# A change to a kernel

A Trainium2 kernel in raw Bass. Each change is traced through the code before it is run; then its result is given, and at the end why.

## The inputs

From the reference program:

~~~python
D_MODEL = 1024
BATCH = 1
SEQ = 256
DEPTH = 2
PLE_DIM = 256
N_EVEN = (DEPTH + 1) // 2
N_ODD = DEPTH // 2
DA_HEADS = 4
DA_HEAD_DIM = 64
DA_V_DIM = 2 * DA_HEAD_DIM
DA_QK_WIDTH = DA_HEADS * 2 * DA_HEAD_DIM
DA_WIDTH = DA_HEADS * DA_V_DIM
ROPE_THETA = 500000.0
ROT_DIM = DA_HEAD_DIM // 4
Q_BLOCK = 128
SC_WIDTH = 512
SC_WIDTH_CONV = 3
EVEN_IN_WIDTH = 3 * DA_QK_WIDTH // 2 * 2 // 2 * 0 + DA_QK_WIDTH * 2 + DA_WIDTH + 3 * SC_WIDTH
GM_WIDTH = D_MODEL
GM_GROUPS = 8
GM_GROUP_CH = GM_WIDTH // GM_GROUPS
GM_CHUNK = 128
D_FF = 2816
N_EXPERTS = 8
TOP_K = 2
MOE_BLOCK = 256
RMS_EPS = 1e-6
LN_EPS = 1e-5
HEAD_DIM = 64
D_MIX = D_MODEL
N_MIXERS = 4
N_GROUP_HEADS = D_MIX // (N_MIXERS * HEAD_DIM)
QB = 128
NEG = -1e30
TINY = 1e-30
BIG = 1e9
SWA_HEADS = N_GROUP_HEADS
SWA_KV_HEADS = 2
SWA_WINDOW = 128
MLA_HEADS = N_GROUP_HEADS
MLA_Q_RANK = 3 * D_MODEL // 16
MLA_KV_RANK = D_MODEL // 8
MLA_NOPE = 64
MLA_ROPE = 32
MLA_V = 64
ROPE_THETA_2 = 10000.0
NSA_CMP_LEN = 32
def setup_inputs(seed=0):
    out = dict(first_inputs(seed))
    for name, value in second_inputs(seed + 1).items():
        if name != "x":
            out[name + "_2"] = value
    return out
def setup_inputs(seed=0):
    import zlib
    import numpy as np
    out = dict(_drawn_inputs(seed))
    spreads = {}
    factors = {'ln_ple': 3.44,
     'c_ln_b': 4.944,
     'norm_mix_g_2': 8.0,
     'norm_mlp_g_2': 4.542,
     'b_ada_2': 2.674,
     'swa_sinks_2': 28.112,
     'mla_q_norm_g_2': 8.0,
     'mla_kv_norm_g_2': 8.0,
     'nsa_cmp_pos_k_2': 8.0,
     'nsa_cmp_pos_v_2': 31.15,
     'nsa_cmp_k_w1_2': 4.334,
     'nsa_cmp_k_w2_2': 4.198,
     'final_norm_g_2': 8.293}
    for name, (base, spread) in spreads.items():
        noise = np.random.default_rng([zlib.crc32(name.encode()), seed]).standard_normal(out[name].shape)
        drawn = base * np.exp(spread * noise) if base else spread * noise
        out[name] = jnp.asarray(drawn.astype(out[name].dtype))
    for name, factor in factors.items():
        out[name] = (out[name] * factor).astype(out[name].dtype)
    return out
~~~

## The kernel

This version passes the check below. Parts that the changes do not touch are left out, as marked.

~~~python
import math
from contextlib import ExitStack
import numpy as np
import concourse.bass as bass
from concourse import mybir
F32 = mybir.dt.float32
F32R = mybir.dt.float32r
I32 = mybir.dt.int32
U32 = mybir.dt.uint32
ALU = mybir.AluOpType
ACT = mybir.ActivationFunctionType
AX = mybir.AxisListType
P = 128
D = 1024
S = 256
KT = D // P
QB = S // P
BANK = 512
# ... lines 19 to 21 left out
PAIRS = 3
MOE_PAIRS = 4
F1 = 2816
NE = 8
# ... lines 26 to 52 left out
W_CIN = W_PLE0 + 5
W_COUT = W_CIN + 8
# ... lines 55 to 88 left out
def buffers_of_halves():
    moe = range(2 * W_MOE, 2 * W_PLE1)
    buffer = [(m - moe.start) % MOE_PAIRS if m in moe else m % PAIRS for m in range(2 * SLOTS)]
    held, before = {}, []
    for m, b in enumerate(buffer):
        before.append(held.get(b, -1))
        held[b] = m
    return buffer, before
# ... lines 97 to 117 left out
for _n, _w in [("gain", 80), ("subln", 1), ("conv", 12), ("invf", 1), ("bs", 8), ("router", 64),
               ("iota", 8), ("c", 8), ("bada", 64), ("mlag", 6), ("pos", 64), ("nsac", 2 * NCMP), ("ident", P),
               ("qscale", 6), ("cmpw2", 2 * 192), ("before", P), ("slot", 2 * P), ("rot0", P), ("rotm", P), ("cosm", S), ("sinm", S),
               ("alibi", 2 * S), ("causal", 2 * S), ("window", 2 * S), ("ple", 4 * S)]:
    COLS[_n] = (_at, _at + _w)
    _at += _w
# ... lines 124 to 130 stand in the diff
SCALED_AT = {k: 3 * i for i, k in enumerate(k for k in range(10) if k not in RAW)}
ROOTS_AT = {2: 5, 3: 7, 5: 12}
NORMS = ["mix0", "ffn0", "ple0", "mix1", "ffn1", "ple1", "b0mix", "b0mlp", "b1mix", "b1mlp"]
def attention_groups(block_layer):
    if block_layer is None:
# ... lines 136 to 149 left out
def build(nc, a, out):
    stream, consts, pos, c_in_row, lam_in, ln_rows, w_s, sinks, bada_rows, fin_row, x_in = (
        a[n] for n in ("stream", "consts", "pos", "c", "lam", "ln_rows", "w_s", "sinks", "bada_rows", "fin_row", "x"))
    with ExitStack() as ctx:
        def sb(name, shape, dt=F32):
            return ctx.enter_context(nc.sbuf_tensor(name, shape, dt))
        def sem(name):
            return ctx.enter_context(nc.semaphore(name))
        ps = ctx.enter_context(nc.psum_tensor("ps", [P, 8, BANK], F32))
        ring = sb("ring", [P, RING, SLOT])
        w_hi = sb("w_hi", [P, PAIRS, HALF], F32R)
        w_lo = sb("w_lo", [P, PAIRS, HALF], F32R)
        x_hi = sb("x_hi", [P, KT, S], F32R)
        x_lo = sb("x_lo", [P, KT, S], F32R)
        h_hi = sb("h_hi", [P, 2, BANK], F32R)
        h_lo = sb("h_lo", [P, 2, BANK], F32R)
        resid = sb("resid", [P, QB, D])
        xT = sb("xT", [P, KT, S])
# ... lines 168 to 172 left out
        ones = sb("ones", [P, P])
        stat = sb("stat", [P, 16])
# ... lines 175 to 189 left out
        top = sb("top", [P, QB, 8])
        topi = sb("topi", [P, QB, 8], U32)
        route = sb("route", [P, QB, 4, 8])
        logit = sb("logit", [P, QB, 8])
        member = sb("member", [P, QB, NE])
        place = sb("place", [P, QB, NE + 1])
# ... lines 196 to 200 left out
        most = sb("most", [P, 8])
# ... lines 202 to 206 left out
        def col(name, a=0, n=None):
            lo, hi = COLS[name]
            return con[:, lo + a:(lo + a + n if n is not None else hi)]
        ident = col("ident")
# ... lines 211 to 216 left out
        v_rows = arena[:, 2048:4096].rearrange("p (b n) -> p b n", b=QB)
# ... lines 218 to 249 left out
        y_hi = nc.alloc_sbuf_tensor_at("y_hi", [P, D], F32R, offset=top_at)
        y_lo = nc.alloc_sbuf_tensor_at("y_lo", [P, D], F32R, offset=top_at + 4 * D)
        y_slots = nc.alloc_sbuf_tensor_at("y_slots", [P, D], F32, offset=top_at)
        x_store = nc.dram_tensor("x_store", (NE * P, D), F32, kind="Internal").ap()
        y_store = nc.dram_tensor("y_store", ((NE - 1) * P, D), F32, kind="Internal").ap()
        pickT = h_hi[:, 0, 256:512]
        probT = nc.alloc_sbuf_tensor_at("probT", [P, 2, 8, P], F32, offset=top_at)
        scratch = xT[:, :, :].rearrange("p k s -> p (k s)")
        blk = scratch[:, 1024:1536].rearrange("p (v l n) -> p v l n", v=2, n=16)
        def half_buffer(m):
            b = BUFFER[m]
            return (w_hi[:, b, :], w_lo[:, b, :]) if b < PAIRS else (w_hi3[:, :], w_lo3[:, :])
        def bank(b, n=1):
# ... lines 263 to 276 left out
        consts_made = sem("consts_made")
        root_asked = sem("root_asked")
        root_ready = sem("root_ready")
        rows_scaled = sem("rows_scaled")
        rowsT_ready = sem("rowsT_ready")
# ... lines 282 to 287 stand in the diff
        out_ready = sem("out_ready")
        squared = sem("squared")
        normed = sem("normed")
        projT_kept = sem("projT_kept")
        vrows_kept = sem("vrows_kept")
# ... lines 293 to 318 left out
        resid_ready = sem("resid_ready")
# ... lines 320 to 328 left out
        logits_ready = sem("logits_ready")
        route_asked = sem("route_asked")
        route_exp = sem("route_exp")
# ... lines 332 to 384 left out
        dve_step = sem("dve_step")
# ... lines 386 to 400 left out
        def bc(ap, n):
            return ap.unsqueeze(2).broadcast_to([ap.shape[0], ap.shape[1], n])
# ... lines 403 to 406 left out
        def _(sp):
            sp.dma_start(resid[:, :, :], x_in.rearrange("(b p) n -> p b n", p=P)).then_inc(resid_in, 16)
# ... lines 409 to 429 left out
        def _(pe):
# ... lines 431 to 437 left out
            unsplit = [None]
            def keep_warm(n, b):
                for _ in range(n):
                    pe.matmul(ps[:, b, :], x_hi[:, 6, 0:P], x_lo[:, 4:6, :].rearrange("p a s -> p (a s)"),
                              start=True, stop=True)
            def rowsT(k):
                def turn(t, f):
                    at = ps[:, 4 + f // 2, (f % 2) * S + t * P:(f % 2) * S + (t + 1) * P]
                    c = slice(f * P, (f + 1) * P)
                    return pe.transpose(at, (resid if k == 6 or k in RAW else rows)[:, t, c], ident)
                def scaled(n):
                    if k in RAW:
# ... lines 450 to 456 stand in the diff
                    turn(0, f)
                scaled(2)
                for f in range(KT):
                    if f == 4:
                        if k in RAW:
                            scaled(3)
                        for late in range(4, KT):
                            turn(0, late)
                        if k not in RAW:
                            scaled(3)
# ... lines 467 to 474 stand in the diff
                    if k == KT - 1:
                        unsplit[0] = None
            def feature_tile(m, b, i):
                w = half_slot(m, KT)
                for k in range(KT):
                    x_tile(k)
                    last = product(ps[:, b, i * S:(i + 1) * S], [v[:, k, :] for v in w],
                                   (x_hi[:, k, :], x_lo[:, k, :]), k == 0, k == KT - 1)
# ... lines 483 to 496 left out
            def row_part(w, t, lhs, b0, start, stop):
                for h in range(2):
                    row_end[0] = product(ps[:, b0 + 2 * t + h, :], [v[:, t * P:(t + 1) * P] for v in lhs],
                                            [v[:, 0, h * BANK:(h + 1) * BANK] for v in w], start, stop)
# ... lines 501 to 717 left out
            def gated_transposes(t):
                pe.wait_ge(gated, t + 1)
                for half in range(2):
                    for i in range(4):
                        f = 4 * half + i
                        last = pe.transpose(ps[:, 2 * t + half, i * P:(i + 1) * P], rows[:, t, f * P:(f + 1) * P], ident)
                    last.then_inc(catT_ready, 1)
            u0, c0 = 2 * (W_CIN + 4), 2 * W_COUT
# ... lines 726 to 729 left out
            for t in range(QB):
                for k in range(5, KT):
                    if t == 0:
                        w.append(half_slot(u0 + k, 1))
                    if (t, k) == (1, KT - 1):
                        gated_transposes(0)
                    row_part(w[k - 5], t, (x_hi[:, k, :], x_lo[:, k, :]), 4, False, k == KT - 1)
# ... lines 737 to 749 left out
                    if (t, k) == (0, 2):
                        gated_transposes(1)
                    row_part(w[k], t, (x_hi[:, k, :], x_lo[:, k, :]), 4, k == 0, False)
                    if t == 1:
                        row_end[0].then_inc(half_done, 1)
# ... lines 755 to 775 stand in the diff
                for half_ in range(2):
                    for i in range(4):
                        f = 4 * half_ + i
                        for t in range(QB):
                            last = pe.matmul(ps[:, 6 + half_, i * P:(i + 1) * P], rows[:, t, f * P:(f + 1) * P],
                                             sel[:, t, :], start=t == 0, stop=t == 1)
                    last.then_inc(w.gather_ready, 1)
            def turn_slots(e):
                pe.wait_ge(x_slots_in, 16 * e)
                for half_ in range(2):
                    for i in range(4):
                        f = 4 * half_ + i
                        last = pe.transpose(ps[:, 6 + half_, i * P:(i + 1) * P], x_slots[:, f * P:(f + 1) * P], ident)
                    last.then_inc(moe.gather_ready, 1)
            def moe_up(m, k0, s, c0):
                w = half_slot(m, 2)
                for i in range(2):
                    k = k0 + i
                    last = product(ps[:, s % 2, :], [v[:, k, c0:c0 + P] for v in (x_hi, x_lo)],
                                   [v[:, i, :] for v in w], k == 0, k == KT - 1)
                last.then_inc(half_done, 1)
            def moe_turn(s):
                pe.wait_ge(moe.hid_ready, s + 1)
                for i in range(2):
                    c = 256 * (s % 2) + i * P
                    last = pe.transpose(ps[:, 2, c:c + P], hid_rows[:, s % 2, i * P:(i + 1) * P], ident)
# ... lines 802 to 1107 left out
        def _(dve):
            steps = [0]
            def link(ins):
                steps[0] += 1
                ins.then_inc(dve_step, 1)
                dve.wait_ge(dve_step, steps[0])
# ... lines 1114 to 1136 left out
            def split_to(m_end):
                for m in range(split_at[0], min(m_end, split_end[0])):
                    if m % 2 == 0:
                        for slot in ada_before(m // 2):
                            fold(slot)
                    dve.wait_ge(hi_ready, m + 1)
                    a = m % 2 * HALF
                    hi, lo = half_buffer(m)
                    q = PLACE["work", m // 2]
                    dve.tensor_tensor(lo, ring[:, q % RING, a:a + HALF], hi.bitcast(F32), ALU.subtract)\
                        .then_inc(lo_ready, 1)
                    split_at[0] = m + 1
# ... lines 1149 to 1155 left out
            def root(src, n, scale, eps):
                dve.tensor_scalar(stat[:, 0:n], src, scale, eps, ALU.mult, ALU.add).then_inc(root_asked, 1)
                roots[0] += 1
                dve.wait_ge(root_ready, roots[0])
# ... lines 1160 to 1162 left out
            def ask_root(k, t):
                if k == 6:
                    sum_of_squares(6, 2 * t + 2)
                    m, q = stat[:, 2 * t:2 * t + 1], stat[:, 2 * t + 1:2 * t + 2]
                    dve.tensor_scalar(m, stat[:, 8 + 2 * t:9 + 2 * t], 1.0 / D, RMS_EPS, ALU.mult, ALU.add)
                    link(dve.tensor_scalar(q, stat[:, 9 + 2 * t:10 + 2 * t], 1.0 / D, None, ALU.mult))
                    ins = dve.scalar_tensor_tensor(out=q, in0=m, scalar=RMS_EPS, in1=q, op0=ALU.mult, op1=ALU.add)
                elif t == 0:
                    if SQUARES[k] == 2:
                        link(dve.tensor_tensor_reduce(out=rows[:, 0, :], in0=resid[:, 0, :], in1=resid[:, 0, :],
                                                      scale=1.0, scalar=0.0, op0=ALU.mult, op1=ALU.add,
                                                      accum_out=stat[:, 8:9]))
                    else:
                        sum_of_squares(k, 1)
                    ins = dve.tensor_scalar(stat[:, 0:1], stat[:, 8:9], 1.0 / D, RMS_EPS, ALU.mult, ALU.add)
                else:
                    sum_of_squares(k, SQUARES[k] - 1)
                    link(dve.tensor_scalar(stat[:, 1:2], stat[:, 9:10], 1.0 / D, RMS_EPS, ALU.mult, ALU.add))
                    sum_of_squares(k, SQUARES[k])
                    ins = dve.scalar_tensor_tensor(out=stat[:, 1:2], in0=stat[:, 10:11], scalar=1.0 / D,
                                                   in1=stat[:, 1:2], op0=ALU.mult, op1=ALU.add)
                ins.then_inc(root_asked, 1)
                roots[0] += 1
                asked[t] = roots[0]
            asked = [0, 0]
            def scale(k, t):
                dve.wait_ge(root_ready, asked[t])
                if k == 10:
                    dve.scalar_tensor_tensor(out=rows[:, t, :], in0=resid[:, t, :], scalar=stat[:, t:t + 1],
                                             in1=ln_g, op0=ALU.mult, op1=ALU.mult).then_inc(out_ready, 1)
                else:
                    r = stat[:, 2 * t + 1:2 * t + 2] if k == 6 else stat[:, t:t + 1]
                    src, dst = (rows, resid) if k == 6 else (resid, rows)
                    if k == 4:
                        dve.wait_ge(moe_gain_in, 16)
                        for c in (slice(0, BANK), slice(BANK, D)):
                            ins = dve.scalar_tensor_tensor(out=rows[:, t, c], in0=resid[:, t, c], scalar=r,
                                                           in1=moe_gain[:, c], op0=ALU.mult, op1=ALU.mult)
                            if (t, c.start) != (0, 0):
                                ins.then_inc(rows_scaled, 1)
                        return
                    for c in [slice(0, D)] if t == 0 else [slice(0, BANK), slice(BANK, D)]:
                        dve.tensor_scalar(dst[:, t, c], src[:, t, c], r, None, ALU.mult).then_inc(rows_scaled, 1)
            def norm(k, gain, shift=None, next_half=None, before=None, between=None, early=False):
                if not early and k not in RAW:
                    ask_root(k, 1)
                if before is not None:
                    before()
                if next_half is not None:
                    split_to(next_half)
                if k not in RAW:
                    scale(k, 1)
                if next_half is not None:
# ... lines 1216 to 1227 stand in the diff
                                      shift[:, f:f + 1], ALU.mult, ALU.add).then_inc(gained, 1)
                turns = {0: (0, 1), 2: (4,), 3: (5,)} if shift is not None else {}
                for f in range(KT):
                    for ahead_ in turns.get(f, ()):
                        modulate(ahead_)
                    dve.wait_ge(normed_hi, KT * NORM_AT[k] + (f + 1 if shift is not None else f // 2 * 2 + 2))
                    hi = x_hi[:, f, :].bitcast(F32)
                    if shift is not None:
                        if f in OWN_TILES:
                            dve.wait_ge(gained, GAINED_AT[k] + OWN_TILES.index(f) + 1)
                        else:
                            dve.wait_ge(modulated, 4 * (k - 6) + ACT_TILES.index(f) + 1)
                        ins = dve.tensor_tensor(x_lo[:, f, :], xT[:, f, :], hi, ALU.subtract)
                    else:
                        ins = dve.scalar_tensor_tensor(out=x_lo[:, f, :], in0=ps[:, 4 + f // 2, (f % 2) * S:(f % 2 + 1) * S],
                                                       scalar=gain[:, f:f + 1], in1=hi, op0=ALU.mult, op1=ALU.subtract)
                    ins.then_inc(normed, 1)
            def gain(k):
                return col("gain", 8 * k, 8)
            branches = [0]
            def add_branch(k, end, gate=None, first_half=0, b0=4):
                split_to(2 * end)
                branches[0] += 1
                for t in range(QB):
# ... lines 1252 to 1256 left out
                    if gate is not None:
                        link(dve.tensor_tensor(rows[:, t, :], src, gate, ALU.mult))
                        src = rows[:, t, :]
                    soon = gate is None or first_half
                    if t == 0:
# ... lines 1262 to 1275 stand in the diff
                ask_root(k, 1)
            def attention_parts(layer):
                groups = attention_groups(layer)
                base = GROUP_BASE[0 if layer is None else layer + 1]
                def soften(i):
# ... lines 1281 to 1293 left out
                    if kind in ("diff", "mla"):
                        table = col("causal", qb * S, kw)
                    else:
                        table = {"swa": col("window", qb * S, kw), "nsac": col("nsac", qb * NCMP, NCMP)}\
                            .get(kind, col("alibi", qb * S, kw))
                    for u in range(4):
                        o = head_of(kind, u)
                        slope = SLOPES[{"swa": 0, "moba": 2}.get(kind, 1) + 3 * o]
                        scale = {"mla": 96.0 ** -0.5, "diff": 0.125}.get(kind, slope)
# ... lines 1303 to 1375 left out
            def keep_gated(t):
                for half in range(2):
                    dve.wait_ge(catT_hi, 2 + 2 * t + half + 1)
                    at = slice(None), slice(4 * half, 4 * half + 4), slice(t * P, (t + 1) * P)
                    dve.tensor_tensor(x_lo[at], ps[:, 2 * t + half, :].rearrange("p (f s) -> p f s", f=4),
                                      x_hi[at].bitcast(F32), ALU.subtract).then_inc(catT_kept, 1)
            def keep_cat(count, before, gain=None):
                for n in range(count):
                    dve.wait_ge(catT_hi, before + n + 1)
# ... lines 1385 to 1394 left out
            def first_heads(before):
                for t in range(QB):
                    dve.wait_ge(catT_hi, before + t + 1)
                    hi, lo = (v.rearrange("p (a b) s -> p a b s", b=2)[:, 0:4:3, :, t * P:(t + 1) * P]
                              for v in (x_hi, x_lo))
                    dve.tensor_tensor(lo, ps[:, t, :].rearrange("p (a b s) -> p a b s", a=2, b=2), hi.bitcast(F32),
                                      ALU.subtract).then_inc(catT_kept, 1)
            def two_heads(f0, b, before):
                dve.wait_ge(catT_hi, before + 1)
                hi, lo = (v[:, f0:f0 + 2, :].rearrange("p f (t s) -> p t f s", t=2) for v in (x_hi, x_lo))
                dve.tensor_tensor(lo, ps[:, b, :].rearrange("p (t f s) -> p t f s", t=2, f=2), hi.bitcast(F32),
                                  ALU.subtract).then_inc(catT_kept, 1)
# ... lines 1407 to 1411 left out
            def scale_columns(l, i):
                dve.wait_ge(ada_taken, 2 * l + i + 1)
                dve.scalar_tensor_tensor(out=modg[:, i, :], in0=ada[:, 16 * i + 8:16 * i + 16], scalar=1.0,
                                         in1=gain(6 + 2 * l + i), op0=ALU.add, op1=ALU.mult).then_inc(modg_ready, 1)
                dve.wait_ge(modg_ready, 2 * l + i + 1)
            dve.memset(ones[:, :], 1.0).then_inc(consts_made, 1)
# ... lines 1418 to 1515 left out
            dve.tensor_scalar(stat[:, 0:8], stat[:, 8:16], 1.0 / P, RMS_EPS, ALU.mult, ALU.add).then_inc(root_asked, 1)
            roots[0] += 1
            split_to(reach(2 * (W_BCH + 4) + 1))
            dve.wait_ge(root_ready, roots[0])
# ... lines 1520 to 1538 left out
            def split_ple(layer):
                split(h_hi[:, 0, :], h_lo[:, 0, :], col("ple", 2 * S * layer, 2 * S)).then_inc(ple_split, 1)
# ... lines 1541 to 1544 left out
            def ple(layer, k, last=None):
# ... lines 1546 to 1548 left out
                for t in range(QB):
# ... lines 1550 to 1553 left out
                    for half in range(2):
# ... lines 1555 to 1558 left out
                        ins.then_inc(resid_ready, 1)
                        if last is not None and half == 1:
                            dve.wait_ge(resid_ready, 4 * (k - 1) + 2 * t + 2)
# ... lines 1562 to 1576 left out
            for t in range(QB):
                dve.wait_ge(gelu_done, 2 * t + 2)
                for half in range(2):
                    ins = dve.bn_stats(bn[:, t, half, :], v_rows[:, t, half * BANK:(half + 1) * BANK])
                link(ins)
                link(dve.bn_aggr(mv[:, t, :], bn[:, t].rearrange("p a b -> p (a b)")))
                link(dve.tensor_copy(stat[:, 8 + t:9 + t], mv[:, t, 1:2]))
            dve.tensor_scalar(stat[:, 4:6], stat[:, 8:10], 1.0, LN_EPS, ALU.mult, ALU.add).then_inc(root_asked, 1)
            roots[0] += 1
            split_to(reach(u0 + 1))
            dve.wait_ge(root_ready, roots[0])
            dve.wait_ge(ln_in, 16 * 3)
            for t in range(QB):
                split_to(reach(u0 + 2 * t + 1))
                link(dve.tensor_scalar(v_rows[:, t, :], v_rows[:, t, :], mv[:, t, 0:1], stat[:, 4 + t:5 + t],
                                       ALU.subtract, ALU.mult))
                link(dve.tensor_tensor(v_rows[:, t, :], v_rows[:, t, :], ln_g, ALU.mult))
                split_to(reach(u0 + 2 * t + 2))
                dve.tensor_tensor(v_rows[:, t, :], v_rows[:, t, :], ln_b, ALU.add).then_inc(vn_ready, 1)
            split_to(reach(u0 + 5))
            for t in range(QB):
                for half in range(2):
                    dve.wait_ge(gelu_done, 4 + 2 * t + half + 1)
                    dve.wait_ge(spatial_ready, 2 * t + half + 1)
                    for i in range(4):
                        g = 4 * half + i
                        ins = dve.scalar_tensor_tensor(out=rows[:, t, g * P:(g + 1) * P],
                                                       in0=ps[:, 2 * t + half, i * P:(i + 1) * P],
                                                       scalar=col("bs", g, 1), in1=u_rows[:, t, g * P:(g + 1) * P],
                                                       op0=ALU.add, op1=ALU.mult)
                ins.then_inc(gated, 1)
                split_to(reach(u0 + 6 + 2 * t))
# ... lines 1609 to 1626 stand in the diff
            link(dve.reciprocal(prob[3], prob[2]))
            dve.tensor_tensor(prob[4], prob[1], prob[3], ALU.mult)
            for t in range(QB):
                for n in range(2):
                    ins = dve.tensor_scalar(route[:, t, 2 + n, :], col("iota"), route[:, t, 0, n:n + 1],
                                            None, ALU.is_equal)
            link(ins)
            link(dve.tensor_tensor(member[:, :, :], route[:, :, 2, :], route[:, :, 3, :], ALU.add))
            for t in range(QB):
                for n in range(2):
                    dve.tensor_copy(chosen[:, t, n, :], route[:, t, 2 + n, :])
                    ins = dve.tensor_scalar(route[:, t, 2 + n, :], route[:, t, 2 + n, :], route[:, t, 1, 3 + n:4 + n],
                                            None, ALU.mult)
# ... lines 1640 to 1651 stand in the diff
            dve.wait_ge(routed, 1)
            def select(w, n):
                rank = col("slot", w.chunk * P, P)
                e = slice(n, n + 1) if isinstance(n, int) else bass.ds(n, 1)
                for t in range(QB):
                    pl = place[:, t, e]
# ... lines 1658 to 1661 left out
            def take(w, counts, c0=0):
                for h in range(2):
                    dve.wait_ge(w.gathered_hi, counts[h])
                    f = slice(4 * h, 4 * h + 4)
                    dve.tensor_tensor(x_lo[:, f, c0:c0 + P], ps[:, 6 + h, :].rearrange("p (f c) -> p f c", f=4), x_hi[:, f, c0:c0 + P].bitcast(F32),
                                      ALU.subtract).then_inc(w.gathered_lo, 1)
            def find_spots():
                over, at = spots[:, 0], spots[:, 1]
                dve.tensor_scalar(over, place[:, :, 0:NE], float(P), float(1 << 16), ALU.is_ge, ALU.mult)
                link(dve.scalar_tensor_tensor(out=at, in0=rep(col("iota"), QB), scalar=float(P), in1=place[:, :, 0:NE],
# ... lines 1672 to 1676 left out
                link(dve.tensor_reduce(spot.rearrange("p b c -> p (b c)"), chosen.rearrange("p b c e -> p (b c) e"),
                                       AX.X, ALU.add))
                dve.tensor_copy(spot_i[:, :, :], spot[:, :, :]).then_inc(spots_ready, 1)
            def merge_picked(t, n):
# ... lines 1681 to 1684 left out
                dve.scalar_tensor_tensor(out=resid[:, t, :], in0=picked[:, t, n, :], scalar=route[:, t, 1, 3 + n:4 + n],
                                         in1=resid[:, t, :], op0=ALU.mult, op1=ALU.add).then_inc(tokens_merged, 1)
            def moe_lo(s):
                dve.wait_ge(moe.hidT_hi, s + 1)
                c = 256 * (s % 2)
                dve.tensor_tensor(h_lo[:, s % 2, 0:256], ps[:, 2, c:c + 256], h_hi[:, s % 2, 0:256].bitcast(F32),
                                  ALU.subtract).then_inc(moe.hidT_lo, 1)
# ... lines 1692 to 1724 left out
            def more_experts(w):
                select(w, 0)
                take(w, [1, 2])
                dve.memset(most[:, 2:3], 0.0).then_inc(w.merged, 1)
# ... lines 1729 to 1732 left out
            def expert(w, turn, x, at):
                def e(per, plus):
                    return turn * (2 * per) + (x * per + plus)
                def ahead(halves):
                    for m in range(at[0], min(x * EH + halves + PAIRS, BODY)):
                        dve.wait_ge(w.hi_ready, turn * BODY + (2 * w.first + m + 1))
                        a = m % 2 * HALF
                        dve.tensor_tensor(w_lo[:, m % PAIRS, :], ring[:, m // 2 % RING, a:a + HALF],
                                          w_hi[:, m % PAIRS, :].bitcast(F32), ALU.subtract).then_inc(w.lo_ready, 1)
                        at[0] = m + 1
                def lo(j):
                    dve.wait_ge(w.hidT_hi, e(J1, j + 1))
                    c = 256 * (j % 2)
                    dve.tensor_tensor(h_lo[:, j % 2, 0:256], ps[:, 2, c:c + 256], h_hi[:, j % 2, 0:256].bitcast(F32),
                                      ALU.subtract).then_inc(w.hidT_lo, 1)
# ... lines 1748 to 1775 left out
            def gain_finals(t):
                dve.wait_ge(fin_in, 16)
                dve.tensor_tensor(rows[:, t, :], resid[:, t, :], ln_g, ALU.mult).then_inc(finals_gained, 1)
# ... lines 1779 to 1785 left out
            with dve.If(fitting(dve)):
                split_y(NE - 1)
                split_to(2 * W_PLE1 + 1)
                for t in range(QB):
                    moe_merge(NE - 1, t).then_inc(resid_ready, 2)
# ... lines 1791 to 1794 left out
            with dve.Else():
# ... lines 1796 to 1801 left out
                dve.memset(most[:, 1:2], 0.0).then_inc(resid_ready, 4)
# ... lines 1803 to 1912 left out
        def _(act):
            steps = [0]
            def link(ins):
                steps[0] += 1
                ins.then_inc(act_step, 1)
                act.wait_ge(act_step, steps[0])
            split_at, split_end = [0], [2 * W_PLE1]
            def split_to(m_end):
                for m in range(split_at[0], min(m_end, split_end[0])):
                    q, a = PLACE["work", m // 2], m % 2 * HALF
                    act.wait_ge(landed[q % RING], 16 * (q // RING + 1))
                    if BEFORE[m] >= 0:
                        act.wait_ge(half_done, BEFORE[m] + 1)
                    act.activation(half_buffer(m)[0], ring[:, q % RING, a:a + HALF], ACT.Copy).then_inc(hi_ready, 1)
                    split_at[0] = m + 1
# ... lines 1928 to 1930 left out
            def square(src, junk, n):
                act.activation(junk, src, ACT.Square, accum_out=stat[:, n:n + 1]).then_inc(squared, 1)
            def roots_of(k):
                act.wait_ge(root_ready, ROOTS_AT[k] + 2)
            def square_rows(k, splits=None):
                added = 4 * (k - 1)
                halves = [slice(h * BANK, (h + 1) * BANK) for h in range(2)]
                if k == 6:
                    for t in range(QB):
                        act.wait_ge(resid_ready, added + 2 * t + 2)
                        square(resid[:, t, :], scratch[:, t * D:(t + 1) * D], 8 + 2 * t)
                        act.wait_ge(finals_gained, t + 1)
                        act.wait_ge(squared, sum(SQUARES[:k]) + 2 * t + 1)
                        square(rows[:, t, :], scratch[:, t * D:(t + 1) * D], 9 + 2 * t)
                        if t == 0:
                            split_to(splits)
                    return
                if SQUARES[k] == 3:
                    act.wait_ge(resid_ready, added + 2)
                    square(resid[:, 0, :], scratch[:, 0:D], 8)
                if splits is not None:
                    split_to(splits)
                for h in range(2):
                    if k:
                        act.wait_ge(resid_ready, added + 3 + h)
                    square(resid[:, 1, halves[h]], scratch[:, D + h * BANK:D + (h + 1) * BANK], 9 + h)
            def norm_hi(k, splits=None, between=None):
# ... lines 1958 to 1963 left out
                def tile_(f):
                    act.wait_ge(rowsT_ready, 4 * k + f // 2 + 1)
# ... lines 1966 to 1973 left out
                for f in range(KT):
                    if k < 6:
                        ins = act.activation(x_hi[:, f, :], tile_(f), ACT.Copy, scale=col("gain", 8 * k + f, 1))
                    else:
                        if f in turns:
                            modulate(turns[f])
                        if f in OWN_TILES:
                            act.wait_ge(gained, GAINED_AT[k] + OWN_TILES.index(f) + 1)
# ... lines 1982 to 1994 left out
            act.activation(csilu[:, :], col("c"), ACT.Silu).then_inc(csilu_ready, 1)
            def keep_tiles(dst, count, n0, first=0):
                for s in range(first, count):
                    slots_done(n0 + s + 1)
                    act.activation(dst[:, 2 * s:2 * s + 2, :].rearrange("p a s -> p (a s)"),
                                   ps[:, s % 4, :], ACT.Copy).then_inc(projT_kept, 1)
# ... lines 2001 to 2016 left out
            def attention_parts(layer):
# ... lines 2018 to 2030 left out
                def keep(i):
# ... lines 2032 to 2038 left out
                    act.activation(probT[0:kp, g % 2, 0:4 * nkb, :].rearrange("p a b -> p (a b)"),
                                   bank(4, 2)[0:kp, 0:4 * nkb * P], ACT.Copy).then_inc(probT_kept, 1)
                return exps, keep
            def keep_heads(gain):
                for t in range(QB):
                    act.wait_ge(catT_ready, t + 1)
                    act.activation(h_hi[:, :, :].rearrange("p a (b s) -> p (a b) s", b=2)[:, :, t * P:(t + 1) * P],
                                   ps[:, 4 + 2 * t, :].rearrange("p (f s) -> p f s", f=4),
                                   ACT.Copy, scale=gain).then_inc(catT_hi, 1)
            def keep_cat(count, before, gain=None):
                for n in range(count):
                    act.wait_ge(catT_ready, before + n + 1)
                    t, half = (n, 0) if count == 2 else (n // 2, n % 2)
                    act.activation(x_hi[:, 4 * half:4 * half + 4, t * P:(t + 1) * P],
                                   ps[:, 4 + 2 * t + half, :].rearrange("p (f s) -> p f s", f=4),
                                   ACT.Copy, scale=1.0 if gain is None else gain).then_inc(catT_hi, 1)
            def first_heads(before):
                for t in range(QB):
                    act.wait_ge(catT_ready, before + t + 1)
# ... lines 2058 to 2060 left out
            def two_heads(f0, b, before):
                act.wait_ge(catT_ready, before + 1)
                act.activation(x_hi[:, f0:f0 + 2, :].rearrange("p f (t s) -> p t f s", t=2),
                               ps[:, b, :].rearrange("p (t f s) -> p t f s", t=2, f=2), ACT.Copy).then_inc(catT_hi, 1)
# ... lines 2065 to 2075 left out
            act.activation(lam[:, 2:4], lam[:, 0:2], ACT.Exp).then_inc(lam_exp, 1)
            slots_done(W_V + 2)
            act.activation(v1.rearrange("p b n -> p (b n)"), bank(0, 2), ACT.Copy).then_inc(vrows_kept, 1)
# ... lines 2079 to 2110 left out
            def ple(layer):
                slots_done((W_PLE0, W_PLE1)[layer] + 4)
                roots_of((2, 5)[layer])
                for b in range(4):
                    act.activation(rows[:, b // 2, (b % 2) * BANK:(b % 2 + 1) * BANK], ps[:, b, :], ACT.Sigmoid,
                                   scale=stat[:, b // 2:b // 2 + 1]).then_inc(ple_gated, 1)
# ... lines 2117 to 2125 left out
            norm_hi(3, 2 * W_CIN + PAIRS)
# ... lines 2127 to 2130 left out
            act.dma_start(x_store.rearrange("(e p) n -> p e n", p=P),
                          x_slots.unsqueeze(1).broadcast_to([P, NE, D])).then_inc(store_cleared, 16)
            def gelu(dst, b0, t):
                for half in range(2):
                    act.activation(dst[:, t, half * BANK:(half + 1) * BANK], ps[:, b0 + 2 * t + half, :], ACT.Gelu,
                                   scale=stat[:, t:t + 1]).then_inc(gelu_done, 1)
            def keep_gated(t):
                for half in range(2):
                    act.wait_ge(catT_ready, 2 + 2 * t + half + 1)
                    act.activation(x_hi[:, 4 * half:4 * half + 4, t * P:(t + 1) * P],
                                   ps[:, 2 * t + half, :].rearrange("p (f s) -> p f s", f=4), ACT.Copy).then_inc(catT_hi, 1)
# ... lines 2142 to 2145 left out
            gelu(v_rows, 0, 0)
            split_to(reach(u0))
            gelu(v_rows, 0, 1)
# ... lines 2149 to 2151 left out
            split_to(reach(u0 + 7))
            keep_gated(0)
            act.wait_ge(half_done, u0 + KT)
            gelu(u_rows, 4, 1)
            split_to(reach(u0 + KT))
# ... lines 2157 to 2167 stand in the diff
                    f = slice(4 * h, 4 * h + 4)
                    act.activation(x_hi[:, f, c0:c0 + P], ps[:, 6 + h, :].rearrange("p (f c) -> p f c", f=4), ACT.Copy)\
                        .then_inc(w.gathered_hi, 1)
            def moe_hi(s):
                act.wait_ge(moe.hidT_ready, s + 1)
                c = 256 * (s % 2)
                act.activation(h_hi[:, s % 2, 0:256], ps[:, 2, c:c + 256], ACT.Copy).then_inc(moe.hidT_hi, 1)
            def keep_y(e):
# ... lines 2176 to 2179 left out
                for h in range(2):
                    act.activation(to[:, h * BANK:(h + 1) * BANK], ps[:, 4 + h, :], ACT.Copy).then_inc(moe.y_kept, 1)
            def moe_step(s):
# ... lines 2183 to 2191 left out
                if e == NE - 1 and j == 5:
                    act.wait_ge(moe.selT_ready, 1)
                    act.activation(pickT, ps[:, 3, 0:256], ACT.Copy).then_inc(moe.selT_kept, 1)
# ... lines 2195 to 2202 left out
            def expert(w, turn, x, at):
                def e(per, plus):
                    return turn * (2 * per) + (x * per + plus)
                def ahead(halves):
                    for m in range(at[0], min(x * EH + halves + PAIRS, BODY)):
# ... lines 2208 to 2210 left out
                        if m >= PAIRS:
                            act.wait_ge(w.done, turn * BODY + (2 * w.first + m + 1 - PAIRS))
# ... lines 2213 to 2219 left out
                def hi(j):
                    act.wait_ge(w.hidT_ready, e(J1, j + 1))
                    c = 256 * (j % 2)
                    act.activation(h_hi[:, j % 2, 0:256], ps[:, 2, c:c + 256], ACT.Copy).then_inc(w.hidT_hi, 1)
# ... lines 2224 to 2265 left out
            for l in range(2):
# ... lines 2267 to 2276 left out
                act.activation(v2.rearrange("p b n -> p (b n)"), bank(4, 2), ACT.Copy).then_inc(vrows_kept, 1)
# ... lines 2278 to 2284 left out
                def keep_queries():
                    act.wait_ge(half_done, h0 + 2 * B_SMALL + 1)
                    act.activation(qm.rearrange("p h s -> p (h s)"), bank(2, 2), ACT.Copy).then_inc(mlaheads_kept, 1)
# ... lines 2288 to 2291 left out
                def keep_values():
                    act.wait_ge(half_done, h0 + 2 * B_SMALL + 2)
                    act.activation(vm.rearrange("p b n -> p (b n)"), bank(2), ACT.Copy).then_inc(mlaheads_kept, 1)
# ... lines 2295 to 2298 left out
                def keep_columns():
                    act.wait_ge(cmpT_ready, l + 1)
                    act.activation(hidc[:, :, 0:NCMP], ps[:, 7, 0:32].rearrange("p (v n) -> p v n", v=2)[:, :, 0:NCMP],
                                   ACT.Copy).then_inc(cmpact_ready, 1)
                def keep_blocks():
                    act.wait_ge(cmp_ready, l + 1)
                    link(act.activation(kcmp[:, 0:NCMP], ps[:, 7, 32:32 + NCMP], ACT.Copy))
                    act.activation(vcmp[0:NCMP, :], ps[0:NCMP, 7, 64:128], ACT.Copy).then_inc(cmp_kept, 1)
# ... lines 2307 to 2353 left out
        def _(pool):
# ... lines 2355 to 2357 left out
            def root(at, w):
                pool.wait_ge(root_asked, roots[0] + 1)
                pool.tensor_tensor(stat[:, at:at + w], stat[:, at:at + w], neghalf[:, 0:w], ALU.pow)\
                    .then_inc(root_ready, 1)
# ... lines 2362 to 2429 left out
        both = np.concatenate([w[:, 256 * j:256 * (j + 1)] for w in (w1, w3)], 1)
# ... lines 2431 to 2512 left out
    half = 8
# ... lines 2514 to 2519 left out
    con["router"] = row_tiles(np.asarray(i["router_w"])[0], KT)
# ... lines 2521 to 2597 left out
~~~

## The check

Each version is built for the chip and then run in the instruction-level simulator with its race detector on. The run must end, and the outputs must be finite and agree with the reference within bounds. A version can fail by a data race, a semaphore race, a deadlock, NaN or inf, wrong values, a read of memory that it has not written, or a refusal by the build. The simulator fills memory that was never written with NaN and refuses most reads of bytes that still belong to an earlier tile. The race detector takes semaphore waits and drains, with what follows from them, as order. Queue order serves between TensorE's matmuls and transposes, except in the row-tile case below; on another engine it does not order a compute instruction's write after an earlier compute instruction's read, whatever the distance. It also counts as data races, when nothing orders them, two engines on one PSUM bank and 32-partition quadrant, reads included; two matmuls from different row tiles of one tiling mode into one bank and quadrant; and two Pool instructions in which different Q7 cores both read or both write the same 16 partitions, the cores being counted from each operand's start partition. A wait on an engine's compute instruction covers its earlier compute instructions. Most reads of SBUF or PSUM bytes last written under another tensor's name are refused, padding included.

## Change 1, to the kernel above

~~~diff
--- before.py
+++ after.py
@@ -124,7 +124,7 @@
 NCOLS = _at
 FIRST_COLS = COLS["cmpw2"][0]
 NORM_AT = {k: i for i, k in enumerate((0, 1, 2, 3, 5, 6, 7, 8, 9))}
-GAINED_AT = {4: 0, 6: 4, 7: 8, 8: 12, 9: 16}
+GAINED_AT = {6: 0, 7: 4, 8: 8, 9: 12}
 OWN_TILES, ACT_TILES = (0, 1, 4, 5), (2, 3, 6, 7)
 SQUARES = (2, 3, 3, 3, 3, 3, 4, 3, 3, 3, 3)
 RAW = (2, 3, 5)
@@ -282,6 +282,7 @@
         gained = sem("gained")
         normed_hi = sem("normed_hi")
         first_rows = sem("first_rows")
+        router_rows = sem("router_rows")
         finals_gained = sem("finals_gained")
         modg_ready = sem("modg_ready")
         modulated = sem("modulated")
@@ -450,7 +451,7 @@
                         pe.wait_ge(resid_ready, 4 * (k - 1) + 1 + n)
                     else:
                         pe.wait_ge(rows_scaled, SCALED_AT[k] + n)
-                if k in (1, 4, 6, 7, 9):
+                if k in (1, 6, 7, 9):
                     keep_warm(18, 6 if k in (7, 9) else 2)
                 scaled(1)
                 for f in range(4):
@@ -467,8 +468,7 @@
                     last = turn(1, f)
                     if f % 2:
                         last.then_inc(rowsT_ready, 1)
-                if k != 4:
-                    unsplit[0] = KT * NORM_AT[k]
+                unsplit[0] = KT * NORM_AT[k]
             def x_tile(k):
                 if unsplit[0] is not None:
                     pe.wait_ge(normed, unsplit[0] + k + 1)
@@ -755,21 +755,27 @@
             for k in (3, 4):
                 row_tile(c0 + k, (x_hi[:, k, :], x_lo[:, k, :]), 4, False, False)
             last_rows(c0 + 5, [(x_hi[:, k, :], x_lo[:, k, :]) for k in range(5, KT)], 4, False)
-            rowsT(4)
-            keep_warm(4, 2)
-            pe.wait_ge(gained, GAINED_AT[4] + 4)
+            for t in range(QB):
+                for half in range(2):
+                    pe.wait_ge(resid_ready, 4 * 3 + (2, 3 + half)[t])
+                    for i in range(4):
+                        f = 4 * half + i
+                        last = pe.transpose(ps[:, 2 * t + half, i * P:(i + 1) * P], resid[:, t, f * P:(f + 1) * P], ident)
+                    last.then_inc(rowsT_ready, 1)
             for t in range(QB):
                 for k in range(KT):
-                    last = pe.matmul(ps[:, 0, t * 8:(t + 1) * 8], xT[:, k, t * P:(t + 1) * P],
+                    if k % 4 == 0:
+                        pe.wait_ge(router_rows, 2 * t + k // 4 + 1)
+                    last = pe.matmul(ps[:, 4 + 3 * t, 0:8], xT[:, k, t * P:(t + 1) * P],
                                      col("router", k * 8, 8), start=k == 0, stop=k == KT - 1)
-            last.then_inc(logits_ready, 1)
+                last.then_inc(logits_ready, 1)
             keep_warm(18, 2)
             pe.wait_ge(member_ready, 1)
-            pe.matmul(ps[:, 1, 0:8], col("before"), member[:, 0, :], start=True, stop=True)
-            pe.matmul(ps[:, 1, 8:16], col("before"), member[:, 1, :], start=True, stop=False)
-            pe.matmul(ps[:, 1, 8:16], ones[:, :], member[:, 0, :], start=False, stop=True)
+            pe.matmul(ps[:, 5, 0:8], col("before"), member[:, 0, :], start=True, stop=True)
+            pe.matmul(ps[:, 5, 8:16], col("before"), member[:, 1, :], start=True, stop=False)
+            pe.matmul(ps[:, 5, 8:16], ones[:, :], member[:, 0, :], start=False, stop=True)
             for t in range(QB):
-                last = pe.matmul(ps[:, 1, 16:24], ones[:, :], member[:, t, :], start=t == 0, stop=t == 1)
+                last = pe.matmul(ps[:, 5, 16:24], ones[:, :], member[:, t, :], start=t == 0, stop=t == 1)
             last.then_inc(ranks_ready, 1)
             def gather(w, ready):
                 pe.wait_ge(w.sel_ready, ready)
@@ -1216,12 +1222,6 @@
                     split_to(next_half + 1)
                 if between is not None:
                     between()
-                if k == 4:
-                    for b in range(4):
-                        dve.wait_ge(rowsT_ready, 4 * k + b + 1)
-                        dve.tensor_copy(xT[:, 2 * b:2 * b + 2, :].rearrange("p f s -> p (f s)"), ps[:, 4 + b, :])\
-                            .then_inc(gained, 1)
-                    return
                 def modulate(f):
                     dve.wait_ge(rowsT_ready, 4 * k + f // 2 + 1)
                     dve.tensor_scalar(xT[:, f, :], ps[:, 4 + f // 2, (f % 2) * S:(f % 2 + 1) * S], gain[:, f:f + 1],
@@ -1262,14 +1262,14 @@
                         dve.tensor_tensor(resid[:, t, :], resid[:, t, :], src, ALU.add).then_inc(resid_ready, 2)
                         if first_half:
                             split_to(2 * end + first_half)
-                    if t == (0 if soon else 1) and k not in RAW:
+                    if t == (0 if soon else 1) and k not in RAW and k != 4:
                         ask_root(k, 0)
                     if t == 1:
                         for h in range(2):
                             c = slice(h * BANK, (h + 1) * BANK)
                             dve.tensor_tensor(resid[:, t, c], resid[:, t, c], src[:, c], ALU.add)\
                                 .then_inc(resid_ready, 1)
-                if k not in RAW:
+                if k not in RAW and k != 4:
                     scale(k, 0)
             def late_roots(k):
                 ask_root(k, 0)
@@ -1609,18 +1609,21 @@
                 keep_gated(t)
                 if t == 0:
                     split_to(reach(u0 + 7))
+            link(dve.tensor_tensor(col("router").rearrange("p (k e) -> p k e", e=NE),
+                                   col("router").rearrange("p (k e) -> p k e", e=NE), bc(gain(4), NE), ALU.mult))
             add_branch(4, W_COUT + 4, first_half=1)
-            norm(4, gain(4))
-            dve.wait_ge(logits_ready, 1)
-            link(dve.tensor_copy(logit[:, :, :].rearrange("p b e -> p (b e)"), ps[:, 0, 0:16]))
+            ask_root(4, 0)
+            scale(4, 0)
             for t in range(QB):
+                if t == 1:
+                    ask_root(4, 1)
+                dve.wait_ge(logits_ready, t + 1)
+                link(dve.tensor_copy(logit[:, t, :], ps[:, 4 + 3 * t, 0:8]))
                 link(dve.max(top[:, t, :], logit[:, t, :]))
+                dve.tensor_tensor(route[:, t, 1, 0:1], top[:, t, 1:2], top[:, t, 0:1], ALU.subtract)\
+                    .then_inc(route_asked, 1)
                 link(dve.max_index(topi[:, t, :], top[:, t, :], logit[:, t, :]))
                 link(dve.tensor_copy(route[:, t, 0, :], topi[:, t, :]))
-                ins = dve.tensor_tensor(route[:, t, 1, 0:1], top[:, t, 1:2], top[:, t, 0:1], ALU.subtract)
-                if t == 0:
-                    link(ins)
-            ins.then_inc(route_asked, 1)
             dve.wait_ge(route_exp, 2)
             prob = [route[:, :, 1, n:n + 1].rearrange("p b o -> p (b o)") for n in range(5)]
             link(dve.tensor_scalar(prob[2], prob[1], 1.0, None, ALU.add))
@@ -1640,12 +1643,13 @@
             link(ins)
             link(dve.tensor_tensor(route[:, :, 2, :], route[:, :, 2, :], route[:, :, 3, :], ALU.add))
             dve.memset(most[:, 0:1], 0.0).then_inc(member_ready, 1)
+            scale(4, 1)
             dve.wait_ge(ranks_ready, 1)
             dve.tensor_copy(gate[:, :, 0:NE], route[:, :, 2, :])
-            link(dve.tensor_copy(place[:, :, 0:NE], ps[:, 1, 0:16].rearrange("p (b e) -> p b e", b=QB)))
+            link(dve.tensor_copy(place[:, :, 0:NE], ps[:, 5, 0:16].rearrange("p (b e) -> p b e", b=QB)))
             dve.memset(gate[:, :, NE:NE + 1], 0.0)
             dve.memset(place[:, :, NE:NE + 1], -1.0)
-            link(dve.tensor_reduce(most[:, 0:1], ps[:, 1, 16:24], AX.X, ALU.max))
+            link(dve.tensor_reduce(most[:, 0:1], ps[:, 5, 16:24], AX.X, ALU.max))
             link(dve.tensor_copy(most_i[:, :], most[:, 0:1]))
             link(dve.tensor_scalar(member[:, :, :], member[:, :, :], -1000.0, 1000.0, ALU.mult, ALU.add))
             dve.tensor_tensor(place[:, :, 0:NE], place[:, :, 0:NE], member[:, :, :], ALU.add).then_inc(routed, 1)
@@ -2157,11 +2161,24 @@
             act.wait_ge(vn_ready, 2)
             act.dma_start(moe_gain, ln_rows[2].partition_broadcast(P)).then_inc(moe_gain_in, 16)
             keep_gated(1)
+            split_to(2 * (W_COUT + 4))
+            act.wait_ge(resid_ready, 4 * 3 + 2)
+            square(resid[:, 0, :], v_rows.rearrange("p b n -> p (b n)")[:, 0:D], 8)
             split_to(2 * (W_COUT + 4) + 1)
-            square_rows(4, 2 * (W_COUT + 4) + PAIRS)
-            act.wait_ge(route_asked, 1)
             for t in range(QB):
-                act.activation(route[:, t, 1, 1:2], route[:, t, 1, 0:1], ACT.Exp).then_inc(route_exp, 1)
+                for half in range(2):
+                    act.wait_ge(rowsT_ready, 4 * 4 + 2 * t + half + 1)
+                    act.activation(xT[:, 4 * half:4 * half + 4, t * P:(t + 1) * P],
+                                   ps[:, 2 * t + half, :].rearrange("p (f s) -> p f s", f=4), ACT.Copy)\
+                        .then_inc(router_rows, 1)
+            for half in range(2):
+                square(resid[:, 1, half * BANK:(half + 1) * BANK], v_rows.rearrange("p b n -> p (b n)")[:, D + half * BANK:D + (half + 1) * BANK], 9 + half)
+            split_to(2 * (W_COUT + 4) + PAIRS)
+            act.wait_ge(root_ready, 12)
+            for t in range(QB):
+                act.wait_ge(route_asked, t + 1)
+                act.activation(route[:, t, 1, 1:2], route[:, t, 1, 0:1], ACT.Exp, scale=stat[:, t:t + 1])\
+                    .then_inc(route_exp, 1)
             def take(w, counts, c0=0):
                 for h in range(2):
                     act.wait_ge(w.gather_ready, counts[h])
~~~

### Trace

1. The diff, hunk by hunk.
- `GAINED_AT` drops key 4 and shifts 6..9 to 0, 4, 8, 12.
- New semaphore `router_rows`.
- PE `rowsT`: k = 4 leaves the `keep_warm` list and `unsplit` is set unconditionally.
- PE router part: `resid` is transposed into banks 0..3, with `rowsT_ready` +4. Logits go to banks 4 and 7 with `logits_ready` +2, and ranks go to bank 5.
- DVE `norm` loses its k = 4 branch (xT copies, `gained` +4).
- `add_branch` no longer asks or scales for k = 4.
- DVE multiplies `col("router")` by `gain(4)`, then runs `ask_root(4, 0)`, `scale(4, 0)` and a per-t logit loop with `route_asked` +2. `scale(4, 1)` follows `member_ready`, and reads move to bank 5.
- ACT: squares use `v_rows` as junk, xT is copied from banks 0..3, and Exp takes `scale=stat[:, t:t + 1]`.

2. `gained`: the removed increments were the four at k = 4. The remaining printed ones come from norms with a shift, four each over `OWN_TILES`. Norm 6 then waits for 1..4, norm 7 for 5..8, norm 9 for 13..16. The PE wait `GAINED_AT[4] + 4` is gone too. The counts agree.

3. `rowsT_ready`: a norm k uses 4k+1..4k+4. The new transposes increment at (t, half) = (0,0), (0,1), (1,0), (1,1), giving 17, 18, 19, 20. ACT waits `4 * 4 + 2 * t + half + 1`, the same values. Norm 5 still starts at 21.

4. `resid_ready`: base 12. `add_branch` adds 2 for t = 0 (14), then 1 per half (15, 16). PE waits 14, 14, 15, 16. The transpose of (t=1, half 0) reads columns 0..511, written at 15, and half 1 waits 16. Each read is covered.

5. Are banks 0..3 free when PE writes the transposes? Their last users were `gated_transposes`, read by ACT `keep_gated` (`catT_hi`) and by DVE `keep_gated`. DVE waits for `catT_hi` and performs its own reads before `add_branch` raises `resid_ready` to 14. A DVE semaphore covers its earlier instructions, so `pe.wait_ge(resid_ready, 14)` orders all those reads.

6. Could banks 4, 5, 7 collide? `add_branch` reads 4..7. PE writes bank 4 only after waiting for 16 on its own queue, so the branch reads have ended; bank 7 likewise. DVE reads bank 4 after `logits_ready` 1 while PE works in bank 7, a different bank. Then `keep_warm(18, 2)` writes bank 2, whose ACT read finished at `router_rows` 3, and PE has waited for 4. Ranks in bank 5 wait for `member_ready`. `gather` into 6 and 7 waits for `sel_ready`, which DVE raises after reading bank 7. No two engines meet in a bank there.

7. xT by ACT: who used it before? `scratch` is xT. The passing version wrote `scratch[:, 0:D]` from ACT right after `resid_ready` 14, and ACT's xT writes now come behind rowsT_ready 17, itself behind 14. Its earlier users are followed by the whole cin and cout exchange. PE's logit reads run k = 0..3 behind `router_rows` 2t+1 and k = 4..7 behind 2t+2. ACT writes columns t·128..t·128+127 of tiles 4·half..+3, exactly what those matmuls read. While PE reads t = 0, ACT writes the t = 1 columns, which are disjoint.

8. Is `v_rows` free for the Square junk? DVE normalises it, PE reads it for the spatial product, and DVE waits `spatial_ready` 1..4 before gating. ACT writes it after `resid_ready` 14, which follows those waits. The junk spans 0:D, D:D+512, D+512:2D, which fits the 2048 columns. Nothing printed reads it as data afterwards. What else may lie over that arena stretch is in left-out lines; printed later writers on DVE follow `ask_root(4, 1)`, which waits for the squares.

9. Squares: ACT increments `squared` once for t = 0 and twice for t = 1, total 3 = `SQUARES[4]`. Columns 8, 9, 10 of `stat` match `ask_root`. The t = 1 squares have no direct `resid_ready` wait, but ACT has waited rowsT_ready 20, behind PE's wait for 16. The earlier DVE read of `stat[:, 8:10]` for the layer norm precedes resid_ready 14 as well.

10. Root counts: `ROOTS_AT[3]` = 7 gives 8 and 9, the layer norm 10, k = 4 then 11 and 12, and `ROOTS_AT[5]` = 12 agrees. ACT `wait_ge(root_ready, 12)` therefore covers both columns 0 and 1. The old values in `stat[:, 0:2]` were read by `gelu`, whose last completion DVE awaited at `gelu_done` 8.

11. Is there a cycle? DVE at `ask_root(4, 0)` needs only ACT's first square, issued behind resid_ready 14. Inside `add_branch` DVE awaits `hi_ready` for half 2·end; ACT issues it after that square, needing PE's `half_done` from rows whose matmuls need no further wait. ACT then waits for PE's transposes, which wait for DVE's second block of adds, which needs neither. PE logits t = 0 need router_rows 2, so logits_ready 1 comes. DVE does t = 0, asks root 12 after ACT's t = 1 squares, and Pool answers. ACT waits 12, then route_asked 1 and 2, and DVE waits route_exp 2 after asking both. The ACT splits to +PAIRS sit before that wait, but need the same DVE split progress as before (2·end + 1). The chain has an end.

12. `rows_scaled`: `scale(4, 0)` gives 1 and `scale(4, 1)` gives 2, total 3, so `SCALED_AT[6]` = 9 holds. `rows[:, t, :]` was last read by PE's gated transposes, ordered through `catT_hi`. PE's `gather` reads `rows` behind `sel_ready`, raised by `select`, which follows `scale(4, 1)` in the DVE queue.

13. Does the arithmetic hold? Logits are now Σ resid·gain·router, lacking the row factor 1/rms. It is positive, so max and index are unchanged. Exp computes func(scale·in), and the Trainium skill's page ScalarE: Activation LUTs allows scale as a `[128,1]` pointer, so exp(r·(l2−l1)) equals the old value. `logit` itself has no other printed use. `gain` is 80 columns for ten `NORMS`, with index 4 = `ffn1`; the host fill of it and of `ln_rows[2]` is left out. The product is viewed as [P, 8, 8] with gain stepped by k, matching `col("router", k * 8, 8)`.

14. The router write is linked and lies before resid_ready 14, hence before PE's read. The constant columns below `cmpw2` are in the first group, though their load lines are left out; DVE has already read `bs` and others there.

15. DVE hazards in the loop: `max` is linked before the subtraction and `max_index`. The subtraction into `route[:, t, 1, 0:1]` is read only by ACT behind `route_asked`. `stat[:, t]` is next rewritten for k = 5, after `route_exp` 2 and many links.

16. Operands: transposes are fp32 into PSUM at one bank each, ACT reads PSUM and writes SBUF as [P, 4, 128] on both sides, and Pool touches no PSUM. One more semaphore is added; the total cannot be formed, and the growth is one.

17. Weighing: the riskiest new access is ACT's junk write over `v_rows`, closed by `dve.wait_ge(spatial_ready, 2 * t + half + 1)` before resid_ready 14. The remaining doubt lies in left-out lines: arena overlays, a later use of bank 4 or 5 by warming matmuls, and the host's gain column. The forecast is that the version will pass.

Verdict before the run: it passes the check (chance of passing: 83 in 100).

### Result

The version passed the check.

## Why change 1 passed

A near version failed with a data race:

~~~text
PsumBankConflict: PSUM bank conflict (core 0): DVE READ(ps) and the earlier PE WRITE(ps) both use PSUM bank 4, partitions 0-31, and nothing orders them: the earlier instruction is PE instruction #2582 and engine DVE is only synchronized with PE instructions through #2574.
Prior Instruction I-4386 :  PE Matmult out=[dt.float32@ps_set+2056:[[4096, 128], [1, 8]]] in=[dt.float32@con_set+158:[[4576, 128], [1, 8]], dt.float32@xT_set+1920:[[2048, 128], [1, 128]]] start_tensor_calc=False stop_tensor_calc=True tile_size=(128, 128) tile_position=(0, 0)  update:S[logits_ready]++1
[cut]
~~~

From that version to this one:

~~~diff
--- before.py
+++ after.py
@@ -767,5 +767,5 @@
                     if k % 4 == 0:
                         pe.wait_ge(router_rows, 2 * t + k // 4 + 1)
-                    last = pe.matmul(ps[:, 4, t * 8:(t + 1) * 8], xT[:, k, t * P:(t + 1) * P],
+                    last = pe.matmul(ps[:, 4 + 3 * t, 0:8], xT[:, k, t * P:(t + 1) * P],
                                      col("router", k * 8, 8), start=k == 0, stop=k == KT - 1)
                 last.then_inc(logits_ready, 1)
@@ -1619,5 +1619,5 @@
                     ask_root(4, 1)
                 dve.wait_ge(logits_ready, t + 1)
-                link(dve.tensor_copy(logit[:, t, :], ps[:, 4, t * 8:(t + 1) * 8]))
+                link(dve.tensor_copy(logit[:, t, :], ps[:, 4 + 3 * t, 0:8]))
                 link(dve.max(top[:, t, :], logit[:, t, :]))
                 dve.tensor_tensor(route[:, t, 1, 0:1], top[:, t, 1:2], top[:, t, 0:1], ALU.subtract)\
~~~

The easiest break is the per-token-block pipeline. `last.then_inc(logits_ready, 1)` now fires for each t, so DVE may read block 0's logits while PE still runs the eight matmuls of block 1.

`ps[:, 4 + 3 * t, 0:8]`, used by both the matmul and the DVE copy, puts block 0 in bank 4 and block 1 in bank 7. DVE's bank 4 read then meets no PE write, and bank 7 is read only after `logits_ready` 2. The following `keep_warm(18, 2)` uses bank 2 and the ranks use bank 5.

The near version kept both blocks in bank 4. Its message shows this: the write at offset 2056 is 4·512 + 8, the stationary operand at 1920 is 7·256 + 128 (k = 7, t = 1). DVE was ordered through PE #2574, eight matmuls before #2582. Disjoint columns did not help.

The rule is bank × 32-partition quadrant, stated by the check, the message and the Trainium skill's PSUM page, which says a real overlap raises `PSUM_COLLISION` on the chip. The old code waited once, after all logits, so one bank sufficed. The passing version on a chip: not run.

The trace in hindsight. The forecast was right. Step 6 decided it: "DVE reads bank 4 after `logits_ready` 1 while PE works in bank 7". Step 17 ranked the `v_rows` junk write as riskiest, though the near version broke at the banks.

Step 11 is false in saying the ACT splits "need the same DVE split progress as before (2·end + 1)": their printed waits are `landed` and `half_done` at `BEFORE[m] + 1`, the latter raised by PE. Its conclusion of no cycle stands.

Steps 8, 13, 14 and 17 leaned on left-out arena, host and load lines. The pass settles those doubts for the simulator. The other counts, `rowsT_ready` 17 to 20, roots 11 and 12, `rows_scaled` 9, recount correctly.

To carry over. When one completion wait is split into per-block waits so that a reader starts early, check that the block still being written lies in a different PSUM bank or 32-partition quadrant from the block being read; disjoint columns are not enough.
